# A change to a kernel

A Trainium2 kernel in raw Bass. Each change is traced through the code before it is run; then its result is given, and at the end why.

## The inputs

From the reference program:

~~~python
D_MODEL = 1024
BATCH = 1
SEQ = 512
DEPTH = 1
HG_HEADS = 4
HG_DIM = 128
HG_WIDTH = HG_HEADS * HG_DIM
CHUNK = 64
ATT_Q_HEADS = 8
ATT_KV_HEADS = 2
ATT_HEAD_DIM = 64
ATT_GROUP = ATT_Q_HEADS // ATT_KV_HEADS
ATT_WIDTH = ATT_Q_HEADS * ATT_HEAD_DIM
KV_WIDTH = ATT_KV_HEADS * ATT_HEAD_DIM
WINDOW = 128
BLOCK = 128
NUM_BUCKETS = 32
MAX_DISTANCE = 128
D_FF = 2816
N_MOD = 9
EPS = 1e-6
MIX_WIDTH = HG_WIDTH + ATT_WIDTH
IN_SPLITS = (HG_WIDTH, HG_WIDTH, HG_WIDTH, HG_WIDTH, HG_WIDTH, ATT_WIDTH, KV_WIDTH, KV_WIDTH)
D_IN = sum(IN_SPLITS)
kernel_name = "hybrid_hgrn2_swa_macaron_encoder"
_drawn_inputs = setup_inputs
def setup_inputs(seed: int = 0) -> dict:
    key = jax.random.key(seed)
    ks = jax.random.split(key, 16)
    L, D, F = DEPTH, D_MODEL, D_FF
    nrm = jax.random.normal
    return {
        "x": nrm(ks[0], (BATCH, SEQ, D), jnp.float32),
        "c": nrm(ks[1], (BATCH, D), jnp.float32),
        "w_ada": nrm(ks[2], (L, D, N_MOD * D), jnp.float32) * 0.02,
        "b_ada": nrm(ks[3], (L, N_MOD * D), jnp.float32) * 0.02,
        "norm_g": 1.0 + 0.02 * nrm(ks[4], (L, 3, D), jnp.float32),
        "w_ffn1_in": nrm(ks[5], (L, D, 2 * F), jnp.float32) * D ** -0.5,
        "w_ffn1_out": nrm(ks[6], (L, F, D), jnp.float32) * F ** -0.5,
        "w_ffn2_in": nrm(ks[7], (L, D, 2 * F), jnp.float32) * D ** -0.5,
        "w_ffn2_out": nrm(ks[8], (L, F, D), jnp.float32) * F ** -0.5,
        "w_mix_in": nrm(ks[9], (L, D, D_IN), jnp.float32) * D ** -0.5,
        "w_mix_out": nrm(ks[10], (L, MIX_WIDTH, D), jnp.float32) * MIX_WIDTH ** -0.5,
        "hgrn_lb": nrm(ks[11], (2, L + 1, HG_WIDTH), jnp.float32),
        "hgrn_norm_g": 1.0 + 0.02 * nrm(ks[12], (L, HG_WIDTH), jnp.float32),
        "qk_norm_g": 1.0 + 0.02 * nrm(ks[13], (L, 2, ATT_HEAD_DIM), jnp.float32),
        "attn_sink": 0.5 * nrm(ks[14], (L, ATT_Q_HEADS), jnp.float32),
        "rel_bias": 0.5 * nrm(ks[15], (NUM_BUCKETS, ATT_Q_HEADS), jnp.float32),
    }
def setup_inputs(seed=0):
    import zlib
    import numpy as np
    out = dict(_drawn_inputs(seed))
    spreads = {}
    factors = {'b_ada': 2.725,
     'norm_g': 7.524,
     'hgrn_lb': 4.606,
     'hgrn_norm_g': 8.0,
     'qk_norm_g': 8.0,
     'attn_sink': 8.0,
     'rel_bias': 4.103}
    for name, (base, spread) in spreads.items():
        noise = np.random.default_rng([zlib.crc32(name.encode()), seed]).standard_normal(out[name].shape)
        drawn = base * np.exp(spread * noise) if base else spread * noise
        out[name] = __import__('jax').numpy.asarray(drawn.astype(out[name].dtype))
    for name, factor in factors.items():
        out[name] = (out[name] * factor).astype(out[name].dtype)
    return out
~~~

## The kernel

This version passes the check below. Parts that the changes do not touch are left out, as marked.

~~~python
import math
from contextlib import ExitStack
import concourse.bass as bass
import numpy as np
from concourse import mybir
P = 128
TOK = 512
D = 1024
DT = D // P
TT = TOK // P
FF = 2816
FT = FF // P
FPAIRS = FT // 2
HH = 4
QH, KVH, DH = 8, 2, 64
# ... lines 16 to 20 left out
NB, MAXD = 32, 128
EPS = 1e-6
NEG = -1e30
ROW = 512
BW = 3 * P
# ... lines 26 to 40 left out
Z_AQ, Z_AK, Z_AV, Z_Q, Z_FF, Z_FB, Z_I, Z_G = 0, 4, 5, 6, 10, 14, 18, 22
# ... lines 42 to 49 left out
        half = NB // 2
# ... lines 51 to 68 left out
def build(nc, x, c, w_ada, b_ada, norm_g, w_ffn1_in, w_ffn1_out, w_ffn2_in, w_ffn2_out,
# ... lines 70 to 77 left out
    shear = nc.dram_tensor("bias_shear", [P * (QH * ROW + 1)], f32).ap()
    base = (nc.sbuf_base + 63) // 64 * 64
    top = [base]
    def at(name, shape, dt, offset):
        return nc.alloc_sbuf_tensor_at(name, shape, dt, offset=offset)
    def take(nbytes):
        here = top[0]
        top[0] += (nbytes + 63) // 64 * 64
        return here
    KB = 1024
    TILE = TOK * 4
    xT = at("xT", [P, DT, TOK], f32, take(DT * TILE))
    o_hi = take(DT * TILE)
    o_lo = take(DT * TILE)
# ... lines 92 to 102 stand in the diff
    tot_b = at("tot_b", [P, 1024], f32, o_ada + 16 * KB)
    ident = at("ident", [P, P], f32, take(512))
    ones = at("ones", [P, P], f32, take(512))
    masks = at("masks", [P, LEVELS, P], mybir.dt.uint8, take(1024))
    vec = at("vec", [P, P], f32, take(512))
    modv = at("modv", [P, 9 * DT], f32, take(288))
    cact = at("cact", [P, DT], f32, take(32))
    fac = at("fac", [P, 3, DT], f32, take(96))
# ... lines 111 to 122 left out
    x_nat = at("x_nat", [P, TT, D], f32, region + 64 * KB)
# ... lines 124 to 126 left out
    sq = at("sq", [P, DT, TOK], f32, region)
    tmod = at("tmod", [P, DT, TOK], f32, region + 16 * KB)
    rt = at("rt", [P, TOK], f32, region + 32 * KB)
    rinv = at("rinv", [P, TOK], f32, region + 34 * KB)
# ... lines 131 to 153 left out
    with ctx:
        bank = [ctx.enter_context(nc.psum_tensor(f"bank{i}", [P, TOK], f32)) for i in range(8)]
        def sem(name):
            return ctx.enter_context(nc.semaphore(name))
# ... lines 158 to 164 left out
        raw_ready = [sem("raw_ready0"), sem("raw_ready1")]
        whi_done, wlo_done, stage_done = sem("whi_done"), sem("wlo_done"), sem("stage_done")
        consts_loaded = sem("consts_loaded")
        rows_loaded = sem("rows_loaded")
# ... lines 169 to 186 stand in the diff
        norms = [Norm(r) for r in range(3)]
        x_upd = [sem(f"x_upd{r}") for r in range(3)]
        fac_done = [sem(f"fac_done{r}") for r in range(3)]
        class Ffn:
            def __init__(self, f, n0, w_in, w_out, r):
                self.n0, self.n1, self.r = n0, n0 + 2 * FPAIRS, r
                self.w_in = w_in.rearrange("(k p) m -> p k m", p=P)
# ... lines 194 to 199 stand in the diff
        qk_sqd, qk_ss, qk_rt, qk_rr, qk_bc, qk_n = (sem(n) for n in (
            "qk_sqd", "qk_ss", "qk_rt", "qk_rr", "qk_bc", "qk_n"))
        sel_done = sem("sel_done")
        av_tr, av_cp = sem("av_tr"), sem("av_cp")
        lg_mm, lg_max, lg_neg, lg_exp, lg_snk, lg_den, lg_inv, lg_p = (sem(n) for n in (
            "lg_mm", "lg_max", "lg_neg", "lg_exp", "lg_snk", "lg_den", "lg_inv", "lg_p"))
        p_tr, p_cp, o_mm, o_hid, o_lod = (sem(n) for n in ("p_tr", "p_cp", "o_mm", "o_hid", "o_lod"))
        hg_q, hg_sig, hg_prep, hg_g = sem("hg_q"), sem("hg_sig"), sem("hg_prep"), sem("hg_g")
        hg_qp = sem("hg_qp")
        v_tr, v_act, v_dve = sem("v_tr"), sem("v_act"), sem("v_dve")
# ... lines 210 to 216 left out
        def as_f32(ap):
            return ap.bitcast(f32)
# ... lines 219 to 224 left out
        def unit(u):
            n, j, g = u // QH, u % QH // 2, u % 2
            return n, j, g, j + GRP * g
        UNITS = TT * QH
        def halves(ap, b):
            return ap.rearrange("p (n two b) -> p n two b", two=2, b=b)
# ... lines 231 to 245 stand in the diff
                    sp.dma_start(raw[u][:].rearrange("p (k m) -> p k m", k=DT),
# ... lines 247 to 269 stand in the diff
                    for jj in range(2):
                        for g in range(KVH):
                            col = jj * P + g * DH
                            sp.dma_start(dst[:, :, col:col + DH], wq[:, :, g, 2 * m + jj, :]
                                         ).then_inc(raw_ready[n % 2], 16)
                else:
                    col = 5 * HW_ + AW if m == 2 else (m - 3) * 2 * P
                    sp.dma_start(dst, wmi[:, :, col:col + 2 * P]).then_inc(raw_ready[n % 2], 16)
            for m in range(M_MIXOUT):
                n = N_MIXOUT + m
                slot_free(n)
                dst = raw[n % 2][:].rearrange("p (k m) -> p k m", k=DT)
                wmo = w_mix_out[0][:, 2 * P * m:2 * P * (m + 1)]
                sp.dma_start(dst[:, 0:HH, :], wmo[0:HW_, :].rearrange("(k p) m -> p k m", p=P)
                             ).then_inc(raw_ready[n % 2], 16)
                for g in range(KVH):
# ... lines 286 to 303 stand in the diff
            pool.wait_ge(pool_set, 3)
            nc.gpsimd.memset(relb[NB:NB + 1, :], 1.0).then_inc(pool_set, 1)
# ... lines 306 to 329 stand in the diff
        def _(a):
            sc = nc.scalar
# ... lines 332 to 338 left out
            for half in range(2):
                a.dma_start(rows[R_QKG:R_QKG + 2, half * DH:(half + 1) * DH], qk_norm_g[0]).then_inc(rows_loaded, 16)
            def whi(n, reg=None):
                m = n if reg is None else reg + n
                a.wait_ge(raw_ready[n % 2], raw_value(n) if reg is None else 8 * reg + raw_value(n))
                if n >= 2:
                    a.wait_ge(stage_done, m - 1)
                sc.activation(w_hi[n % 2][:], raw[n % 2][:], ACT.Copy).then_inc(whi_done, 1)
            a.wait_ge(rows_T, 1)
# ... lines 348 to 368 stand in the diff
                                  bias=modv[:, 3 * nm.r * DT + d:3 * nm.r * DT + d + 1]).then_inc(nm.hi, 1)
            norm_stats(norms[0])
            for h in range(QH):
                a.wait_ge(bias_mm, h + 1)
                sc.activation(rowpad[:, h, :], bank[h][:], ACT.Copy).then_inc(rowpad_done, 1)
            a.wait_ge(sink_mm, 1)
            sc.activation(sink_b[:], bank[5][:, 0:QH], ACT.Copy).then_inc(sink_done, 1)
            a.wait_ge(rowpad_done, QH)
            a.dma_start(shear.rearrange("(p e) -> p e", p=P)[:, 0:QH * ROW],
# ... lines 378 to 395 stand in the diff
                with a.Fori(0, (FPAIRS - 3) // 2) as i:
                    for s in range(2):
                        whi(n1 + 2 + s, 2 * i)
                        ahi(2 * i + 2 + s, s)
                if not last:
                    whi(n1 + FPAIRS - 1)
# ... lines 402 to 448 left out
            for u in range(UNITS + 2):
                if u < UNITS:
# ... lines 451 to 453 left out
                    sc.activation(lg[u % 4][:, 0:w * P], lg[u % 4][:, 0:w * P], ACT.Exp,
                                  bias=st[:, 1, u:u + 1], accum_out=st[:, 2, u:u + 1]).then_inc(lg_exp, 1)
                    sc.activation(st[:, 3, u:u + 1], sink_b[:, h:h + 1], ACT.Exp,
                                  bias=st[:, 1, u:u + 1]).then_inc(lg_snk, 1)
# ... lines 458 to 465 left out
            for h in range(HH):
# ... lines 467 to 470 left out
                sc.activation(at1[s][:].rearrange("p s t -> p (s t)"), bank[h][:], ACT.Copy).then_inc(far_act, 1)
# ... lines 472 to 477 left out
            sc.activation(rth[:], bank[4][0:HH, :], ACT.Sqrt, bias=eps_t[0:HH, :], scale=1.0 / P).then_inc(oh_rt, 1)
            for h in range(HH):
                a.wait_ge(oh_m, h + 1)
# ... lines 481 to 492 stand in the diff
        def _(v):
            ve = nc.vector
            def wlo(n, reg=None):
# ... lines 496 to 516 stand in the diff
                return lb_t[:, i, :].rearrange("p (d h) -> p d h", d=2)
            ve.tensor_tensor(dh(0), l0[:, 0], l0[:, 1], ALU.max).then_inc(lb_dve, 1)
            v.wait_ge(lb_dve, 1)
# ... lines 520 to 559 stand in the diff
            ve.reciprocal(lb_t[:, 0, :], lb_t[:, 5, :]).then_inc(lb_dve, 1)
            v.wait_ge(lb_dve, 5)
# ... lines 562 to 616 stand in the diff
                ve.tensor_copy(z[:, 2 * m + 1, :], bank[2 * (m % 2) + 1][:]).then_inc(z_dve, 1)
                wlo(n + 2)
                if m in (7, 9):
# ... lines 620 to 623 left out
                    for h in range(HH):
                        one, low = omlb[:, d * HH + h:d * HH + h + 1], lbv[:, d * HH + h:d * HH + h + 1]
                        ve.tensor_scalar(z[:, zf + h, :], z[:, zf + h, :], one, None, ALU.mult).then_inc(hg_prep, 1)
                        ve.tensor_scalar(gate[d][:, h, :], gate[d][:, h, :], one, low, ALU.mult, ALU.add
# ... lines 628 to 630 left out
                    ve.tensor_tensor(qp[d][:], zt(Z_Q, HH), gate[d][:], ALU.mult).then_inc(hg_qp, 1)
# ... lines 632 to 638 stand in the diff
            ve.reciprocal(rrq[:], rtq[:]).then_inc(qk_rr, 1)
            for j in range(5):
                v.wait_ge(qk_bc, j + 1)
                v.wait_ge(qg_done, 1)
                g = qg8[:] if j < 4 else vec[:, R_QKG + 1:R_QKG + 2]
                ve.scalar_tensor_tensor(z[:, Z_AQ + j, :], z[:, Z_AQ + j, :], g, bank[2 + j % 2][:],
                                        ALU.mult, ALU.mult).then_inc(qk_n, 1)
# ... lines 646 to 741 left out
            for m in range(M_MIXOUT):
                if m < M_MIXOUT - 1:
                    wlo(N_MIXOUT + m + 2)
                v.wait_ge(stage_done, N_MIXOUT + m + 1)
                for cc in range(2):
                    d = 2 * m + cc
                    ve.scalar_tensor_tensor(xT[:, d, :], bank[2 * (m % 2) + cc][:], gates[:, 1, d:d + 1],
# ... lines 749 to 755 stand in the diff
            def three(out_ap, wh, wl, xh, xl, first, last):
# ... lines 757 to 765 stand in the diff
                ins.then_inc(stage_done, 1)
            pe.wait_ge(consts_loaded, 80)
            pe.wait_ge(rows_loaded, 16 * 7)
            te.transpose(bank[0][:, 0:P], rows[:], ident[:]).then_inc(rows_T, 1)
            pe.wait_ge(x_loaded, 16)
            pe.wait_ge(vec_done, 1)
            for d in range(DT):
# ... lines 773 to 799 stand in the diff
                          start=True, stop=True).then_inc(bias_mm, 1)
            pe.wait_ge(rowpad_done, 6)
# ... lines 802 to 853 stand in the diff
                te.transpose(bank[0][:, t * P:(t + 1) * P], z[:, Z_AV, t * P:(t + 1) * P], ident[:])
            ins = None
            for t in range(TT):
                for h in range(HH):
                    ins = te.transpose(bank[4 + t][:, h * P:(h + 1) * P], z[:, Z_I + h, t * P:(t + 1) * P], ident[:])
                    if t == 0 and h == 0:
                        ins.then_inc(av_tr, 1)
                    if h == HH - 1:
                        ins.then_inc(v_tr, 1)
            pe.wait_ge(qk_sqd, 1)
            for j in range(5):
                ins = te.matmul(bank[1][0:10, :], ind_qk[:, 8 - 2 * j:18 - 2 * j], qk_sq[:, j, :],
# ... lines 866 to 873 left out
            def p_transpose(u):
# ... lines 875 to 878 left out
                for i in range(w):
                    ins = te.transpose(bank[4 + u % 2][:, i * P:(i + 1) * P], lg[u % 4][:, i * P:(i + 1) * P], ident[:])
# ... lines 881 to 958 left out
            def values(h):
                pe.wait_ge(far_act, 2 * (h + 1))
                pe.wait_ge(far_dve, h + 1)
                for t in range(TT):
                    for s in range(TT):
# ... lines 964 to 969 left out
                        ins = te.matmul(bank[h][:, t * P:(t + 1) * P], z[:, Z_I + s, h * P:(h + 1) * P], part,
# ... lines 971 to 978 left out
            for h in range(HH):
                pe.wait_ge(o_sqd, h + 1)
                ins = te.matmul(bank[4][0:HH, :], ind_h[:, 3 - h:7 - h], o_sq[:, h, :],
# ... lines 982 to 985 left out
            for h in range(HH):
                te.matmul(bank[(5, 6, 7, 1)[h]][:], ident[0:HH, h:h + 1].to_broadcast([HH, P]), rrh[:],
                          start=True, stop=True).then_inc(oh_bc, 1)
            pe.wait_ge(mx_lo, HH)
            for m in range(M_MIXOUT):
                n = N_MIXOUT + m
                pe.wait_ge(wlo_done, n + 1)
# ... lines 993 to 1005 stand in the diff
    import numpy as _np
# ... lines 1007 to 1020 left out
~~~

## The check

Each version is built for the chip and then run in the instruction-level simulator with its race detector on. The run must end, and the outputs must be finite and agree with the reference within bounds. A version can fail by a data race, a semaphore race, a deadlock, NaN or inf, wrong values, a read of memory that it has not written, or a refusal by the build. The simulator fills memory that was never written with NaN and refuses most reads of bytes that still belong to an earlier tile.

## Change 1, to the kernel above

~~~diff
--- before.py
+++ after.py
@@ -92,11 +92,15 @@
     h_hi = at("h_hi", [P, DT, TOK], f32r, o_hi)
     h_lo = at("h_lo", [P, DT, TOK], f32r, o_lo)
     raw = [at(f"w_raw{s}", [P, 2048], f32, take(8 * KB)) for s in range(2)]
-    w_hi = [at(f"w_hi{s}", [P, 2048], f32r, take(8 * KB)) for s in range(2)]
-    w_lo = [at(f"w_lo{s}", [P, 2048], f32r, take(8 * KB)) for s in range(2)]
+    o_w_hi0, o_w_hi1, o_w_lo0, o_w_lo1 = (take(8 * KB) for _ in range(4))
+    w_hi = [at(f"w_hi{s}", [P, 2048], f32r, o) for s, o in enumerate((o_w_hi0, o_w_hi1))]
+    w_lo = [at(f"w_lo{s}", [P, 2048], f32r, o) for s, o in enumerate((o_w_lo0, o_w_lo1))]
     o_ada = take(20 * KB)
     ada = [at(f"ada{s}", [P, 2, D], f32, o_ada + s * 8 * KB) for s in range(2)]
     ada_acc = at("ada_acc", [P, D], f32, o_ada + 16 * KB)
+    first_ada = ada + [at(f"ada_first{i}", [P, 2, D], f32, o) for i, o in enumerate(
+        (o_hi, o_hi + 8 * KB, o_lo, o_lo + 8 * KB, o_w_hi1, o_w_lo1))]
+    ada_acc2 = at("ada_acc2", [P, 2, D], f32, o_lo + 8 * KB)
     bias = at("bias", [P, QH, BW], f32, o_ada)
     sel_qk = at("sel_qk", [10, 5, P], f32, o_ada + 12 * KB)
     tot_f = at("tot_f", [P, 1024], f32, o_ada + 12 * KB)
@@ -169,18 +173,21 @@
         x_loaded = sem("x_loaded")
         pool_set = sem("pool_set")
         ada_ready = [sem("ada_ready0"), sem("ada_ready1")]
+        first_ready = ada_ready + [sem(f"ada_first_ready{i}") for i in range(6)]
         acc_step, ada_mm, ada_out = sem("acc_step"), sem("ada_mm"), sem("ada_out")
         rows_T, vec_done, cact_done = sem("rows_T"), sem("vec_done"), sem("cact_done")
-        x_tr, xT_act, xT_dve = sem("x_tr"), sem("xT_act"), sem("xT_dve")
+        x_tr, xT_act = sem("x_tr"), sem("xT_act")
         bias_mm, rowpad_done = sem("bias_mm"), sem("rowpad_done")
         bias_stored, bias_loaded = sem("bias_stored"), sem("bias_loaded")
         sink_mm, sink_done = sem("sink_mm"), sem("sink_done")
         lb_dve, lb_exp, qg_done = sem("lb_dve"), sem("lb_exp"), sem("qg_done")
         out_stored = sem("out_stored")
         y_tr, y_done = sem("y_tr"), sem("y_done")
+        FFN_ORDER = (4, 5, 6, 7, 0, 1, 2, 3)
         class Norm:
             def __init__(self, r):
-                self.r, self.bank = r, bank[(0, 0, 4)[r]]
+                self.r, self.bank = r, bank[(0, 4, 4)[r]]
+                self.order = FFN_ORDER if r == 1 else tuple(range(DT))
                 self.sq, self.ss, self.rt = sem(f"n{r}_sq"), sem(f"n{r}_ss"), sem(f"n{r}_rt")
                 self.rinv, self.t = sem(f"n{r}_rinv"), sem(f"n{r}_t")
                 self.hi, self.lo = sem(f"n{r}_hi"), sem(f"n{r}_lo")
@@ -194,6 +201,7 @@
                 self.w_out = w_out.rearrange("(j t p) m -> p j t m", p=P, t=2)
                 self.silu, self.act = sem(f"f{f}_silu"), sem(f"f{f}_act")
                 self.ahi, self.alo = sem(f"f{f}_ahi"), sem(f"f{f}_alo")
+                self.out = sem(f"f{f}_out")
         ffns = [Ffn(1, N_FFN1, w_ffn1_in[0], w_ffn1_out[0], 0),
                 Ffn(2, N_FFN2, w_ffn2_in[0], w_ffn2_out[0], 2)]
         z_act, z_dve = sem("z_act"), sem("z_dve")
@@ -231,15 +239,30 @@
         block = ctx.enter_context(nc.Block())
         @block.sync
         def _(sp):
+            wa = w_ada[0].rearrange("(k p) m -> p k m", p=P)
+            def load_first(v, kk):
+                j = 1 - v
+                sp.dma_start(first_ada[4 * v + kk][:], wa[:, 2 * kk:2 * kk + 2, j * D:(j + 1) * D]
+                             ).then_inc(first_ready[4 * v + kk], 16)
+            def load_ada(v, kk):
+                sp.wait_ge(acc_step, 8 * v + 2 * (kk - 1))
+                sp.dma_start(ada[kk % 2][:], wa[:, 2 * kk:2 * kk + 2, bass.ds(v * D, D)]
+                             ).then_inc(ada_ready[kk % 2], 16)
             sp.dma_start(ident[:], ident_c.ap()).then_inc(consts_loaded, 16)
+            load_first(0, 0)
+            load_first(0, 1)
+            sp.dma_start(x_nat[:], x[0].rearrange("(t p) d -> p t d", p=P)).then_inc(x_loaded, 16)
+            load_first(0, 2)
+            load_first(0, 3)
             sp.dma_start(sink_r[:], attn_sink).then_inc(consts_loaded, 16)
             sp.dma_start(table[:], table_c.ap()).then_inc(consts_loaded, 16)
             sp.dma_start(masks[:], masks_c.ap()).then_inc(consts_loaded, 16)
             sp.dma_start(relb[0:NB, :], rel_bias).then_inc(consts_loaded, 16)
-            sp.dma_start(x_nat[:], x[0].rearrange("(t p) d -> p t d", p=P)).then_inc(x_loaded, 16)
+            for kk in range(4):
+                load_first(1, kk)
             def slot_free(n):
                 sp.wait_ge(wlo_done, n - 1)
-            def load_ffn(f):
+            def load_ffn(f, with_ada):
                 def load_in(i, u, free=True):
                     if free:
                         slot_free(f.n0 + 2 * i + u)
@@ -247,23 +270,44 @@
                                  f.w_in[:, :, bass.ds(u * FF + i * (2 * P), 2 * P)]).then_inc(raw_ready[u], 16)
                 load_in(0, 0, f.n0 > 0)
                 load_in(0, 1, f.n0 > 0)
-                with sp.Fori(1, FPAIRS) as i:
-                    load_in(i, 0)
-                    load_in(i, 1)
+                if with_ada:
+                    with sp.Fori(0, (FPAIRS - 1) // 2) as i:
+                        for q in range(2):
+                            for u in range(2):
+                                load_ada(i + 2, 2 * q + u)
+                                load_in(2 * i + (q + 1), u)
+                else:
+                    with sp.Fori(1, FPAIRS) as i:
+                        load_in(i, 0)
+                        load_in(i, 1)
                 def load_out(j, s):
-                    slot_free(f.n1 + j)
+                    slot_free(j + f.n1)
                     sp.dma_start(raw[s][:].rearrange("p (t m) -> p t m", t=2),
                                  f.w_out[:, bass.ds(j, 1), :, :].rearrange("p o t m -> p (o t) m")
                                  ).then_inc(raw_ready[s], 16)
                 load_out(0, 0)
-                with sp.Fori(0, (FPAIRS - 1) // 2) as i:
-                    load_out(2 * i + 1, 1)
-                    load_out(2 * i + 2, 0)
-            load_ffn(ffns[0])
+                load_out(1, 1)
+                if with_ada:
+                    with sp.Fori(0, 2) as i:
+                        for q in range(4):
+                            load_ada(i + 7, q)
+                            load_out(4 * i + (2 + q), q % 2)
+                    load_out(FPAIRS - 1, 0)
+                else:
+                    with sp.Fori(1, FPAIRS // 2) as i:
+                        load_out(2 * i, 0)
+                        load_out(2 * i + 1, 1)
+                    load_out(FPAIRS - 1, 0)
+            load_ffn(ffns[0], True)
             wmi = w_mix_in[0].rearrange("(k p) m -> p k m", p=P)
             wq = wmi[:, :, 5 * HW_:5 * HW_ + AW].rearrange("p k (g j d) -> p k g j d", g=KVH, j=GRP)
             for m in range(M_MIXIN):
                 n = N_MIXIN + m
+                if m == 2:
+                    sp.wait_ge(bias_stored, 16)
+                    sp.wait_ge(ada_mm, 8)
+                    sp.dma_start(bias[:], shear[P - 1:P - 1 + P * QH * ROW]
+                                 .rearrange("(p h j) -> p h j", h=QH, j=ROW)[:, :, 0:BW]).then_inc(bias_loaded, 16)
                 slot_free(n)
                 dst = raw[n % 2][:].rearrange("p (k m) -> p k m", k=DT)
                 if m < 2:
@@ -286,18 +330,14 @@
                     src = wmo[HW_ + g * GRP * DH:HW_ + (g + 1) * GRP * DH, :]
                     sp.dma_start(dst[g * DH:(g + 1) * DH, HH:DT, :],
                                  src.rearrange("(j d) m -> d j m", d=DH)).then_inc(raw_ready[n % 2], 16)
-            load_ffn(ffns[1])
-            for half in range(2):
-                sp.wait_ge(y_done, 4 * (half + 1))
+            load_ffn(ffns[1], False)
+            for q, half in enumerate((1, 0)):
+                sp.wait_ge(y_done, 4 * (q + 1))
                 sp.dma_start(out[0].rearrange("(t p) d -> p t d", p=P)[:, :, half * 512:(half + 1) * 512],
                              y[:, :, half * 512:(half + 1) * 512]).then_inc(out_stored, 16)
             sp.wait_ge(out_stored, 32)
         @block.gpsimd
         def _(pool):
-            wa = w_ada[0].rearrange("(k p) m -> p k m", p=P)
-            def load_ada(j, kk):
-                pool.dma_start(ada[kk % 2][:], wa[:, 2 * kk:2 * kk + 2, bass.ds(j * D, D)]
-                               ).then_inc(ada_ready[kk % 2], 16)
             nc.gpsimd.memset(rows[:], 0.0).then_inc(pool_set, 1)
             nc.gpsimd.memset(ones[:], 1.0).then_inc(pool_set, 1)
             nc.gpsimd.memset(eps_t[:], EPS).then_inc(pool_set, 1)
@@ -306,24 +346,11 @@
             pool.wait_ge(pool_set, 4)
             nc.gpsimd.memset(ind_qk[:], 0.0).then_inc(pool_set, 1)
             nc.gpsimd.memset(ind_h[:], 0.0).then_inc(pool_set, 1)
-            load_ada(0, 0)
-            load_ada(0, 1)
             pool.wait_ge(pool_set, 6)
             nc.gpsimd.memset(ind_qk[0:DH, 8:9], 1.0).then_inc(pool_set, 1)
             nc.gpsimd.memset(ind_qk[DH:P, 9:10], 1.0).then_inc(pool_set, 1)
             pool.wait_ge(pool_set, 8)
             nc.gpsimd.memset(ind_h[:, 3:4], 1.0).then_inc(pool_set, 1)
-            for kk in range(2, 4):
-                pool.wait_ge(acc_step, 2 * (kk - 1))
-                load_ada(0, kk)
-            with pool.Fori(1, 9) as j:
-                for kk in range(4):
-                    pool.wait_ge(acc_step, 8 * j + 2 * (kk - 1))
-                    load_ada(j, kk)
-            pool.wait_ge(bias_stored, 16)
-            pool.wait_ge(ada_mm, 9)
-            pool.dma_start(bias[:], shear[P - 1:P - 1 + P * QH * ROW]
-                           .rearrange("(p h j) -> p h j", h=QH, j=ROW)[:, :, 0:BW]).then_inc(bias_loaded, 16)
             pool.wait_ge(lg_mm, UNITS)
             nc.gpsimd.memset(a_diag[:], 0.0).then_inc(a_zero, 1)
         @block.scalar
@@ -348,21 +375,21 @@
             sc.activation(vec[:], bank[0][:, 0:P], ACT.Copy).then_inc(vec_done, 1)
             a.wait_ge(vec_done, 1)
             sc.activation(cact[:], vec[:, R_C:R_C + DT], ACT.Silu).then_inc(cact_done, 1)
-            whi(0)
-            whi(1)
-            for d in range(0, DT, 2):
+            for d in range(DT):
                 a.wait_ge(x_tr, d + 1)
                 sc.activation(xT[:, d, :], bank[d][:], ACT.Copy).then_inc(xT_act, 1)
-            def norm_stats(nm):
-                for d in range(DT):
-                    if nm.r:
-                        a.wait_ge(x_upd[nm.r - 1], d + 1)
-                    else:
-                        a.wait_ge(xT_dve if d % 2 else xT_act, d // 2 + 1)
-                    sc.activation(sq[:, d, :], xT[:, d, :], ACT.Square).then_inc(nm.sq, 1)
+            def norm_square(nm, q):
+                a.wait_ge(x_upd[nm.r - 1] if nm.r else xT_act, q + 1)
+                d = nm.order[q]
+                sc.activation(sq[:, d, :], xT[:, d, :], ACT.Square).then_inc(nm.sq, 1)
+            def norm_stats(nm, q0=0):
+                for q in range(q0, DT):
+                    norm_square(nm, q)
                 a.wait_ge(nm.ss, 1)
                 sc.activation(rt[:], nm.bank[:], ACT.Sqrt, bias=eps_t[:], scale=1.0 / D).then_inc(nm.rt, 1)
             def norm_hi(nm):
+                if nm.r == 0:
+                    a.wait_ge(ada_out, 2)
                 for d in range(DT):
                     a.wait_ge(nm.t, d + 1)
                     sc.activation(h_hi[:, d, :], tmod[:, d, :], ACT.Identity,
@@ -378,18 +405,22 @@
                         rowpad[:].rearrange("p h j -> p (h j)")).then_inc(bias_stored, 16)
             a.wait_ge(lb_dve, 3)
             sc.activation(lb_t[:, 3:5, :], lb_t[:, 1:3, :], ACT.Exp).then_inc(lb_exp, 1)
+            whi(0)
             norm_hi(norms[0])
+            a.wait_ge(acc_step, 16)
+            whi(1)
             a.wait_ge(bias_stored, 16)
             def ffn_act(f, last):
+                a.sem_inc(f.silu, 1)
                 with a.Fori(0, FPAIRS) as i:
                     whi(f.n0 + 2, 2 * i)
-                    a.wait_ge(f.act, i)
+                    a.wait_ge(f.act, i + 1)
                     sc.activation(sil[:, 0, :], bank[0][:], ACT.Silu)
                     sc.activation(sil[:, 1, :], bank[1][:], ACT.Silu).then_inc(f.silu, 1)
                     whi(f.n0 + 3, 2 * i)
                 def ahi(j, s):
                     sc.activation(a_hi[s][:], act[:, bass.ds(2 * j, 2), :], ACT.Copy).then_inc(f.ahi, 1)
-                a.wait_ge(f.act, FPAIRS)
+                a.wait_ge(f.act, FPAIRS + 1)
                 ahi(0, 0)
                 ahi(1, 1)
                 n1 = f.n1
@@ -481,12 +512,14 @@
                 sc.activation(h_hi[:, h, :], z[:, Z_Q + h, :], ACT.Copy).then_inc(mx_hi, 1)
             for m in range(M_MIXOUT - 1):
                 whi(N_MIXOUT + m + 2)
-            norm_stats(norms[2])
+                norm_square(norms[2], 2 * m)
+                norm_square(norms[2], 2 * m + 1)
+            norm_stats(norms[2], DT - 2)
             norm_hi(norms[2])
             whi(N_FFN2 + 1)
             ffn_act(ffns[1], True)
-            for d in range(DT):
-                a.wait_ge(y_tr, d + 1)
+            for q, d in enumerate(FFN_ORDER):
+                a.wait_ge(y_tr, q + 1)
                 sc.activation(y[:, :, d * P:(d + 1) * P], bank[d][:].rearrange("p (t q) -> p t q", q=P),
                               ACT.Copy).then_inc(y_done, 1)
         @block.vector
@@ -496,21 +529,22 @@
                 v.wait_ge(whi_done, n + 1 if reg is None else reg + (n + 1))
                 ve.tensor_tensor(w_lo[n % 2][:], raw[n % 2][:], as_f32(w_hi[n % 2][:]), ALU.subtract
                                  ).then_inc(wlo_done, 1)
-            def ada_chunk(j, kk):
-                v.wait_ge(ada_ready[kk % 2], 32 * j + (16 * (kk // 2) + 16))
+            def ada_chunk(vec_no, kk, acc, chunk=None):
+                if chunk is None:
+                    chunk = ada[kk % 2]
+                    v.wait_ge(ada_ready[kk % 2], 32 * vec_no + (16 * (kk // 2) - 32))
                 for t in range(2):
                     k = 2 * kk + t
                     if k == 0:
-                        ins = ve.tensor_scalar(ada_acc[:], ada[0][:, 0, :], cact[:, 0:1], None, ALU.mult)
+                        ins = ve.tensor_scalar(acc, chunk[:, 0, :], cact[:, 0:1], None, ALU.mult)
                     else:
-                        v.wait_ge(acc_step, 8 * j + k)
-                        ins = ve.scalar_tensor_tensor(ada_acc[:], ada[kk % 2][:, t, :], cact[:, k:k + 1],
-                                                      ada_acc[:], ALU.mult, ALU.add)
+                        v.wait_ge(acc_step, 8 * vec_no + k)
+                        ins = ve.scalar_tensor_tensor(acc, chunk[:, t, :], cact[:, k:k + 1], acc, ALU.mult, ALU.add)
                     ins.then_inc(acc_step, 1)
-            def ada_finish(j):
-                v.wait_ge(ada_mm, j + 1)
-                ve.tensor_tensor(modv[:, bass.ds(j * DT, DT)], bank[4][:, 0:DT], vec[:, bass.ds(j * DT, DT)],
-                                 ALU.add).then_inc(ada_out, 1)
+            def ada_finish(vec_no, j, n=1):
+                v.wait_ge(ada_mm, vec_no + 1)
+                ve.tensor_tensor(modv[:, bass.ds(j * DT, n * DT)], bank[3 + n][:, 0:n * DT],
+                                 vec[:, bass.ds(j * DT, n * DT)], ALU.add).then_inc(ada_out, 1)
             v.wait_ge(cact_done, 1)
             l0 = vec[:, R_LB:R_LB + 16].rearrange("p (d l h) -> p l d h", d=2, l=2)
             def dh(i):
@@ -520,40 +554,53 @@
             ve.tensor_tensor(dh(1), l0[:, 0], dh(0), ALU.subtract).then_inc(lb_dve, 1)
             ve.tensor_tensor(dh(2), l0[:, 1], dh(0), ALU.subtract).then_inc(lb_dve, 1)
             ve.tensor_scalar(qg8[:], vec[:, R_QKG:R_QKG + 1], DH ** -0.5, None, ALU.mult).then_inc(qg_done, 1)
-            for j in range(2):
-                for kk in range(4):
-                    ada_chunk(j, kk)
-                if j == 0:
-                    for d in range(1, DT, 2):
-                        v.wait_ge(x_tr, d + 1)
-                        ve.tensor_copy(xT[:, d, :], bank[d][:]).then_inc(xT_dve, 1)
-                ada_finish(j)
-            wlo(0)
-            wlo(1)
             def factor(r, vectors):
                 v.wait_ge(ada_out, vectors)
                 ve.scalar_tensor_tensor(fac[:, r, :], modv[:, (3 * r + 1) * DT:(3 * r + 2) * DT], 1.0,
                                         vec[:, R_NORMG + r * DT:R_NORMG + (r + 1) * DT], ALU.add, ALU.mult
                                         ).then_inc(fac_done[r], 1)
             def branch_gate(r):
-                v.wait_ge(ada_out, 9)
                 ve.tensor_scalar(gates[:, r, :], modv[:, (3 * r + 2) * DT:(3 * r + 3) * DT],
                                  1.0 if r == 1 else 0.5, None, ALU.mult).then_inc(fac_done[r], 1)
-            def norm_dve(nm):
+            def norm_root(nm):
                 v.wait_ge(nm.rt, 1)
                 ve.reciprocal(rinv[:], rt[:]).then_inc(nm.rinv, 1)
                 v.wait_ge(nm.rinv, 1)
                 v.wait_ge(fac_done[nm.r], 1)
+            def norm_t(nm, d):
+                ve.scalar_tensor_tensor(tmod[:, d, :], xT[:, d, :], fac[:, nm.r, d:d + 1], rinv[:],
+                                        ALU.mult, ALU.mult).then_inc(nm.t, 1)
+            def norm_lo(nm, d):
+                v.wait_ge(nm.hi, d + 1)
+                ve.scalar_tensor_tensor(h_lo[:, d, :], tmod[:, d, :],
+                                        modv[:, 3 * nm.r * DT + d:3 * nm.r * DT + d + 1],
+                                        as_f32(h_hi[:, d, :]), ALU.add, ALU.subtract).then_inc(nm.lo, 1)
+            def norm_dve(nm):
+                norm_root(nm)
+                norm_t(nm, 0)
+                norm_t(nm, 1)
                 for d in range(DT):
-                    ve.scalar_tensor_tensor(tmod[:, d, :], xT[:, d, :], fac[:, nm.r, d:d + 1], rinv[:],
-                                            ALU.mult, ALU.mult).then_inc(nm.t, 1)
-                for d in range(DT):
-                    v.wait_ge(nm.hi, d + 1)
-                    ve.scalar_tensor_tensor(h_lo[:, d, :], tmod[:, d, :],
-                                            modv[:, 3 * nm.r * DT + d:3 * nm.r * DT + d + 1],
-                                            as_f32(h_hi[:, d, :]), ALU.add, ALU.subtract).then_inc(nm.lo, 1)
-            factor(0, 2)
-            norm_dve(norms[0])
+                    norm_lo(nm, d)
+                    if d + 2 < DT:
+                        norm_t(nm, d + 2)
+            for kk in range(4):
+                v.wait_ge(first_ready[kk], 16)
+                ada_chunk(0, kk, ada_acc[:], first_ada[kk])
+            ada_finish(0, 1)
+            factor(0, 1)
+            for kk in range(4):
+                v.wait_ge(first_ready[4 + kk], 16)
+                ada_chunk(1, kk, ada_acc[:], first_ada[4 + kk])
+                if kk == 1:
+                    norm_root(norms[0])
+                if kk >= 1:
+                    for d in range((0, 0, 2, 5)[kk], (0, 2, 5, 8)[kk]):
+                        norm_t(norms[0], d)
+            ada_finish(1, 0)
+            wlo(0)
+            for d in range(DT):
+                norm_lo(norms[0], d)
+            wlo(1)
             v.wait_ge(lb_exp, 1)
             ve.tensor_tensor(lb_t[:, 5, :], lb_t[:, 3, :], lb_t[:, 4, :], ALU.add).then_inc(lb_dve, 1)
             v.wait_ge(lb_dve, 4)
@@ -562,55 +609,78 @@
             ve.tensor_tensor(lbv, lb_t[:, 3, :], lb_t[:, 0, :], ALU.mult).then_inc(lb_dve, 1)
             v.wait_ge(lb_dve, 6)
             ve.tensor_scalar(omlb, lbv, -1.0, 1.0, ALU.mult, ALU.add).then_inc(lb_dve, 1)
-            def ffn_dve(f, n_ada, last):
-                def pair(i, with_ada):
+            def ffn_dve(f, with_ada, last):
+                v.sem_inc(f.act, 1)
+                def pair(i, vec_no=None, q=0):
                     wlo(f.n0 + 2, 2 * i)
-                    if with_ada:
-                        ada_chunk(i + 2, 0)
-                        ada_chunk(i + 2, 1)
-                    v.wait_ge(f.silu, i + 1)
+                    if vec_no is not None:
+                        ada_chunk(vec_no, 2 * q, ada_acc[:])
+                    v.wait_ge(f.silu, i + 2)
                     v.wait_ge(stage_done, 2 * i + (f.n0 + 2))
                     for cc in range(2):
                         ins = ve.tensor_tensor(act[:, bass.ds(2 * i + cc, 1), :].rearrange("p o t -> p (o t)"),
                                                sil[:, cc, :], bank[2 + cc][:], ALU.mult)
                     ins.then_inc(f.act, 1)
                     wlo(f.n0 + 3, 2 * i)
-                    if with_ada:
-                        ada_chunk(i + 2, 2)
-                        ada_chunk(i + 2, 3)
-                        ada_finish(i + 2)
-                if n_ada:
-                    with v.Fori(0, n_ada) as i:
-                        pair(i, True)
-                with v.Fori(n_ada, FPAIRS) as i:
-                    pair(i, False)
+                    if vec_no is not None:
+                        ada_chunk(vec_no, 2 * q + 1, ada_acc[:])
+                if with_ada:
+                    with v.Fori(0, (FPAIRS - 1) // 2) as i:
+                        pair(2 * i, i + 2, 0)
+                        pair(2 * i + 1, i + 2, 1)
+                        ada_finish(i + 2, i + 2)
+                    pair(FPAIRS - 1)
+                else:
+                    with v.Fori(0, FPAIRS) as i:
+                        pair(i)
                 def alo(j, s):
                     v.wait_ge(f.ahi, j + 1)
                     ve.tensor_tensor(a_lo[s][:], act[:, bass.ds(2 * j, 2), :], as_f32(a_hi[s][:]), ALU.subtract
                                      ).then_inc(f.alo, 1)
                 alo(0, 0)
                 alo(1, 1)
-                with v.Fori(0, (FPAIRS - 3) // 2) as i:
-                    for s in range(2):
-                        wlo(f.n1 + 2 + s, 2 * i)
-                        alo(2 * i + 2 + s, s)
+                if with_ada:
+                    with v.Fori(0, 2) as i:
+                        for q in range(4):
+                            wlo(f.n1 + 2 + q, 4 * i)
+                            alo(4 * i + (2 + q), q % 2)
+                            ada_chunk(i + 7, q, ada_acc2[:, bass.ds(i, 1), :].rearrange("p o m -> p (o m)"))
+                else:
+                    with v.Fori(0, (FPAIRS - 3) // 2) as i:
+                        for s in range(2):
+                            wlo(f.n1 + 2 + s, 2 * i)
+                            alo(2 * i + 2 + s, s)
                 wlo(f.n1 + FPAIRS - 1)
                 alo(FPAIRS - 1, 0)
                 if not last:
                     wlo(f.n1 + FPAIRS)
-                if n_ada:
+                if with_ada:
+                    v.wait_ge(ada_out, 7)
                     branch_gate(0)
-                    for r in (1, 2):
-                        factor(r, 9)
-                        branch_gate(r)
-                v.wait_ge(stage_done, f.n1 + FPAIRS)
+                    factor(1, 7)
+                    branch_gate(1)
                 v.wait_ge(fac_done[f.r], 2)
-                for d in range(DT):
+                for q, d in enumerate(FFN_ORDER):
+                    if q < DT - 1:
+                        v.wait_ge(f.out, q + 1)
+                    else:
+                        v.wait_ge(stage_done, f.n1 + FPAIRS)
                     ve.scalar_tensor_tensor(xT[:, d, :], bank[d][:], gates[:, f.r, d:d + 1], xT[:, d, :],
                                             ALU.mult, ALU.add).then_inc(x_upd[f.r], 1)
-            ffn_dve(ffns[0], 7, False)
-            norm_dve(norms[1])
+            ffn_dve(ffns[0], True, False)
+            norm_root(norms[1])
+            norm_t(norms[1], 0)
+            norm_t(norms[1], 1)
+            for d in range(DT):
+                if d == 4:
+                    v.wait_ge(ada_mm, 8)
+                norm_lo(norms[1], d)
+                if d + 2 < DT:
+                    norm_t(norms[1], d + 2)
             wlo(N_MIXIN + 1)
+            ada_finish(7, 7, 2)
+            factor(2, 8)
+            branch_gate(2)
             for m in range(M_MIXIN):
                 n = N_MIXIN + m
                 v.wait_ge(stage_done, n + 1)
@@ -632,7 +702,7 @@
             v.wait_ge(v_tr, TT)
             for t in range(1, TT, 2):
                 ve.tensor_copy(z[:, Z_I + t, :], bank[4 + t][:]).then_inc(v_dve, 1)
-            v.wait_ge(ada_mm, 9)
+            v.wait_ge(ada_mm, 8)
             ve.tensor_copy(sel_qk[:].rearrange("p j (g d) -> p (j g) d", g=2),
                            ident[0:10, 0:10].unsqueeze(2).to_broadcast([10, 10, DH])).then_inc(sel_done, 1)
             v.wait_ge(qk_rt, 1)
@@ -749,7 +819,7 @@
                                             xT[:, d, :], ALU.mult, ALU.add).then_inc(x_upd[1], 1)
             norm_dve(norms[2])
             wlo(N_FFN2 + 1)
-            ffn_dve(ffns[1], 0, True)
+            ffn_dve(ffns[1], False, True)
         @block.tensor
         def _(pe):
             te = nc.tensor
@@ -757,9 +827,11 @@
                 te.matmul(out_ap, wh, xh, start=first, stop=False)
                 te.matmul(out_ap, wh, xl, start=False, stop=False)
                 return te.matmul(out_ap, wl, xh, start=False, stop=last)
-            def stage_k8(s, banks):
+            def stage_k8(s, banks, h_ready=None):
                 for cc in range(2):
                     for k in range(DT):
+                        if h_ready is not None and cc == 0:
+                            pe.wait_ge(h_ready, k + 1)
                         col = k * 2 * P + cc * P
                         ins = three(banks[cc][:], w_hi[s][:, col:col + P], w_lo[s][:, col:col + P],
                                     h_hi[:, k, :], h_lo[:, k, :], k == 0, k == DT - 1)
@@ -773,27 +845,28 @@
                 for t in range(TT):
                     ins = te.transpose(bank[d][:, t * P:(t + 1) * P], x_nat[:, t, d * P:(d + 1) * P], ident[:])
                 ins.then_inc(x_tr, 1)
-            def ada_sum(j):
-                pe.wait_ge(acc_step, 8 * j + 8)
-                pe.wait_ge(ada_out, j)
+            def ada_sum(vec_no):
+                pe.wait_ge(acc_step, 8 * vec_no + 8)
+                if not (isinstance(vec_no, int) and vec_no == 0):
+                    pe.wait_ge(ada_out, vec_no)
                 for t in range(DT):
                     ins = te.matmul(bank[4][:, t:t + 1], ada_acc[:, t * P:(t + 1) * P], ones[:, 0:1],
                                     start=True, stop=True)
                 ins.then_inc(ada_mm, 1)
             pe.wait_ge(pool_set, 9)
-            pe.wait_ge(xT_act, 3)
+            def norm_sum(nm, q):
+                pe.wait_ge(nm.sq, q + 1)
+                ins = te.matmul(nm.bank[:], ones[:], sq[:, nm.order[q], :], start=(q == 0), stop=(q == DT - 1))
+                if q == DT - 1:
+                    ins.then_inc(nm.ss, 1)
+            for q in range(DT):
+                norm_sum(norms[0], q)
+            pe.wait_ge(xT_act, 5)
             ada_sum(0)
-            def norm_sum(nm):
-                for d in range(DT):
-                    pe.wait_ge(nm.sq, d + 1)
-                    ins = te.matmul(nm.bank[:], ones[:], sq[:, d, :], start=(d == 0), stop=(d == DT - 1))
-                ins.then_inc(nm.ss, 1)
-            norm_sum(norms[0])
             for h in range(QH):
                 if h == 0:
                     pe.wait_ge(norms[0].rt, 1)
-                    pe.wait_ge(xT_act, 4)
-                    pe.wait_ge(xT_dve, 4)
+                    pe.wait_ge(xT_act, DT)
                 if h == 4:
                     pe.wait_ge(ada_out, 1)
                 te.matmul(bank[h][:], relb[:, h:h + 1].to_broadcast([NB + 1, P]), table[:],
@@ -802,52 +875,70 @@
             te.matmul(bank[5][:, 0:QH], ones[0:1, :], sink_r[:], start=True, stop=True).then_inc(sink_mm, 1)
             ada_sum(1)
             pe.wait_ge(rowpad_done, QH)
-            def ffn_pe(f, n_ada):
-                pe.wait_ge(norms[f.r].lo, DT)
-                def pair(i, with_ada):
+            def ffn_pe(f, with_ada, between):
+                def pair(i):
                     pe.wait_ge(wlo_done, 2 * i + (f.n0 + 1))
-                    pe.wait_ge(f.silu, i)
+                    pe.wait_ge(f.silu, i + 1)
                     stage_k8(0, (bank[0], bank[1]))
+                    up(i)
+                def up(i):
                     pe.wait_ge(wlo_done, 2 * i + (f.n0 + 2))
-                    pe.wait_ge(f.act, i)
+                    pe.wait_ge(f.act, i + 1)
                     stage_k8(1, (bank[2], bank[3]))
-                    if with_ada:
+                pe.wait_ge(wlo_done, f.n0 + 1)
+                pe.wait_ge(f.silu, 1)
+                stage_k8(0, (bank[0], bank[1]), norms[f.r].lo)
+                up(0)
+                if with_ada:
+                    pair(1)
+                    ada_sum(2)
+                    with pe.Fori(1, (FPAIRS - 1) // 2) as i:
+                        pair(2 * i)
+                        pair(2 * i + 1)
                         ada_sum(i + 2)
-                if n_ada:
-                    with pe.Fori(0, n_ada) as i:
-                        pair(i, True)
-                with pe.Fori(n_ada, FPAIRS) as i:
-                    pair(i, False)
-                if n_ada:
-                    pe.wait_ge(ada_out, 9)
+                    pair(FPAIRS - 1)
+                    pe.wait_ge(ada_out, 7)
+                else:
+                    with pe.Fori(1, FPAIRS) as i:
+                        pair(i)
                 def out_stage(j, s, first=False, last=False):
                     pe.wait_ge(wlo_done, j + (f.n1 + 1))
                     pe.wait_ge(f.alo, j + 1)
-                    for d in (4, 5, 6, 7, 0, 1, 2, 3):
+                    for q, d in enumerate(FFN_ORDER):
                         if first and d == 0:
-                            pe.wait_ge(f.silu, FPAIRS)
-                            pe.wait_ge(f.act, FPAIRS)
+                            pe.wait_ge(f.silu, FPAIRS + 1)
+                            pe.wait_ge(f.act, FPAIRS + 1)
                         for t in range(2):
                             col = t * D + d * P
                             ins = three(bank[d][:], w_hi[s][:, col:col + P], w_lo[s][:, col:col + P],
                                         a_hi[s][:, t, :], a_lo[s][:, t, :], first and t == 0, last and t == 1)
-                    ins.then_inc(stage_done, 1)
+                        if q == DT - 1:
+                            ins.then_inc(stage_done, 1)
+                        elif last:
+                            ins.then_inc(f.out, 1)
+                        if last and q >= 3:
+                            between(q - 3)
                 out_stage(0, 0, first=True)
                 with pe.Fori(0, (FPAIRS - 3) // 2) as i:
                     out_stage(2 * i + 1, 1)
                     out_stage(2 * i + 2, 0)
                 out_stage(FPAIRS - 2, 1)
                 out_stage(FPAIRS - 1, 0, last=True)
-            ffn_pe(ffns[0], 7)
-            norm_sum(norms[1])
-            pe.wait_ge(norms[1].lo, DT)
+                for q in range(DT - 3, DT):
+                    between(q)
+            ffn_pe(ffns[0], True, lambda q: norm_sum(norms[1], q))
+            pe.wait_ge(acc_step, 72)
+            for t in range(2 * DT):
+                ins = te.matmul(bank[5][:, t:t + 1], ada_acc2[:, t // DT, t % DT * P:(t % DT + 1) * P], ones[:, 0:1],
+                                start=True, stop=True)
+            ins.then_inc(ada_mm, 1)
             for m in range(M_MIXIN):
                 n = N_MIXIN + m
                 pe.wait_ge(wlo_done, n + 1)
                 if m >= 2:
                     pe.wait_ge(z_act, m - 1)
                     pe.wait_ge(z_dve, m - 1)
-                stage_k8(n % 2, (bank[2 * (m % 2)], bank[2 * (m % 2) + 1]))
+                stage_k8(n % 2, (bank[2 * (m % 2)], bank[2 * (m % 2) + 1]), norms[1].lo if m == 0 else None)
             pe.wait_ge(z_act, M_MIXIN)
             pe.wait_ge(z_dve, M_MIXIN)
             for t in range(TT):
@@ -993,13 +1084,18 @@
                 if m >= 2:
                     pe.wait_ge(x_upd[1], 2 * (m - 1))
                 stage_k8(n % 2, (bank[2 * (m % 2)], bank[2 * (m % 2) + 1]))
-            norm_sum(norms[2])
-            ffn_pe(ffns[1], 0)
-            for d in range(DT):
-                pe.wait_ge(x_upd[2], d + 1)
+                if m:
+                    norm_sum(norms[2], 2 * m - 2)
+                    norm_sum(norms[2], 2 * m - 1)
+            norm_sum(norms[2], DT - 2)
+            norm_sum(norms[2], DT - 1)
+            def output(q):
+                d = FFN_ORDER[q]
+                pe.wait_ge(x_upd[2], q + 1)
                 for t in range(TT):
                     ins = te.transpose(bank[d][:, t * P:(t + 1) * P], xT[:, d, t * P:(t + 1) * P], ident[:])
                 ins.then_inc(y_tr, 1)
+            ffn_pe(ffns[1], False, output)
 _INS = ["x", "c", "w_ada", "b_ada", "norm_g", "w_ffn1_in", "w_ffn1_out", "w_ffn2_in", "w_ffn2_out",
         "w_mix_in", "w_mix_out", "hgrn_lb", "hgrn_norm_g", "qk_norm_g", "attn_sink", "rel_bias"]
 def kernel(**inputs):
~~~

### Trace

1. Hunks in order.
- Layout: `w_hi`/`w_lo` keep their offsets. `first_ada` adds six 8 KB views on `o_hi`, `o_lo`, `o_w_hi1`, `o_w_lo1`. `ada_acc2` sits at `o_lo + 8 KB`.
- Semaphores: six more ready semaphores and `f.out`; `xT_dve` goes. Norm 1 sums in bank 4, in `FFN_ORDER`.
- SP: takes over all ada loads and the bias load; the output halves swap.
- Pool: loses its DMAs.
- ACT: all eight xT copies, `whi(0)`/`whi(1)` later, `norm_square` split, `sem_inc` on silu.
- DVE: vector order 1, 0, 2..8, interleaved norms, early x updates.
- PE: per-k waits in `stage_k8`, `between`, one 16-column sum into bank 5.

2. Is each vector put in its own place? `j = 1 - v` makes v=0 load column block 1, finished by `ada_finish(0, 1)`. v=1 loads block 0, finished by `ada_finish(1, 0)`. `factor(0, 1)` needs only block 1. `norm_hi` adds block 0 and waits `ada_out, 2`, since `nm.t` no longer implies it. `norm_lo` waits `nm.hi`, which follows that wait.

3. Ready values. `ada_ready[0]` gets 16 from `first_ready[0]`. Vector 2 kk=0 waits 64-32=32, kk=2 waits 48, vector 3 kk=0 waits 64, vector 8 kk=2 waits 240. Per parity that is one first load plus two for each of seven vectors: 15·16=240. Is a buffer refilled too soon? `load_ada(v, kk)` waits `8v+2(kk-1)`. For kk=2 that is 8v+2, the end of chunk 0; for kk=0 it is 8v-2, the end of chunk 2 of v-1; for v=2 that is 14, past steps 1 to 4. Each refill therefore also follows the previous wait on its semaphore.

4. Borrowed bytes. `h_hi` held vector 0 chunks 2 and 3; ACT writes it after `ada_out, 2`. `h_lo` held vector 1 chunks 0 and 1; DVE writes it after `ada_finish(1, 0)` waited `ada_mm, 2`, hence acc_step 16. `w_hi1` is written by `whi(1)` after `a.wait_ge(acc_step, 16)`, and `w_lo1` by `wlo(1)` after that. `whi(0)`/`wlo(0)` use unborrowed slots.

5. Start-up banks. Norm 0 sums into bank 0 after `nm.sq` 1, which follows `xT_act`. `ada_sum(0)` writes bank 4 after `xT_act, 5`, exactly d=4. Bias h=0 waits `rt` and `xT_act, DT`; h=4 waits `ada_out, 1`. `ada_sum(1)` follows `rowpad_done, 6`. Could DVE's `norm_root` inside vector 1 block a needed step? It needs `rt`, which needs only ACT squares and PE sums that precede `ada_sum(0)`. The t ranges are 0-1, 2-4, 5-7: all eight.

6. FFN1 input loop. `sem_inc` gives silu and act a base of 1. PE pair i waits silu i+1, met by the Silu of i-1; DVE waits i+2, met by the Silu of i; ACT waits act i+1. The first output stage waits 12, which is 1+11. The increment comes from the same engine ahead of its later ones, so no count is met by the wrong party. It is a sequencer instruction and proves no completion of its engine's earlier compute that the engine has not waited for, but no buffer release rests on it: banks 0 to 3 are already freed by `rowpad_done, QH`, or in FFN2 by the chain from x updates to squares to sums.

7. Can SP's single ordered queue deadlock? i=0: `load_ada(2,0)` needs 14, `load_in(1,0)` needs wlo_done 1, `load_ada(2,1)` 16, `load_in(1,1)` 2. `load_ada(2,2)` needs 18, from chunk (2,0) after `wlo(2)`, whose raw load is already issued. `load_ada(2,3)` needs 20, after `wlo(3)`, also issued. A middle trip repeats this shift by two stages. The last trip, i=4, reaches vector 6 and `load_in(10)`. PE runs pairs 0, 1, `ada_sum(2)`, then i=1..4 gives sums 3..6, then pair 10: ada_mm and ada_out both reach 7.

8. Output loop. SP: j=0, 1, then 4i+2+q = 2..9, then 10. `load_ada(7,2)` needs 58, produced after `wlo(24)` from `load_out(2)`, already issued. `load_ada(8,0)` needs 62, after `wlo(26)` from `load_out(4)`, issued. The non-ada variant covers 2..9 by pairs, then 10. Slot parity agrees with q%2.

9. `ada_acc2` overlays `h_lo` d=4..7. First write: DVE passed `stage_done` 22 in pair 10, so every input stage has read `h_lo`. Last read: the 16 matmuls, ada_mm 8. DVE waits `ada_mm, 8` at d==4, and PE reaches that sum without needing norms[1].lo. `bank[3 + 2]` is bank 5, and modv 56..71 receives blocks 7 and 8. `factor(2, 8)` then waits for them.

10. Last output stage of FFN1. f.out reaches q+1 for q=0..6, and d=3 uses stage_done 33. `between(0)` runs after q=3: it waits sq 1, thus x_upd 1, thus f.out 1. No cycle: DVE's preceding `wlo(33)` needs stage_done 32 only. Norm 1 writes bank 4 after DVE read it. Bank 5 is written after sq 8. Where ACT calls `norm_stats(norms[1])` is left out; the printed DVE order puts `wlo(N_MIXIN + 1)` after the norm.

11. Early squares write `sq` while PE still reads `a_hi[0]`, `a_lo[0]` of stage j=10, and early y copies do so in FFN2. The offsets of a_hi, a_lo and y are left out, so no overlap can be shown. If `act` overlays `sq`, its last reader alo(10) precedes x_upd 1.

12. Mix-out. ACT squares 0..5 in the loop, then 6 and 7. PE sums 2m-2, 2m-1 for m=1..3, then 6, 7, in bank 4, while stages use banks 0-3. The first square follows stage_done 47, so mixer reads are finished by `mx_lo`. `whi(50)` waits stage 49, independent of later sums. The loop has no cycle.

13. Bias load: SP at m==2 waits `ada_mm, 8`, so all ada reads are done before bytes 0..12 KB are replaced; `sel_qk` waits the same value. PE needs no stage m=2 data to reach 8.

14. Output: `output(q)` transposes into bank `FFN_ORDER[q]` after its x_upd. The first four are d=4..7, so y_done 4 covers half 1, which SP stores first.

15. Weighing: every printed count and reuse closes. The riskiest new access is `ada_acc2` over `h_lo`, closed by `stage_done` 22 before and `v.wait_ge(ada_mm, 8)` after. What is left is the unseen placement of a_hi, a_lo and y against the early writes, where an overlap would be a data race. The forecast is that the version passes.

Verdict before the run: it passes the check (chance of passing: 86 in 100).

### Result

The version passed the check.

## Why change 1 passed

A near version read memory that it had not written, or went out of bounds:

~~~text
RuntimeError: Attempt to read data for sbuf tensor modv_76 (id: 33) accessed memory that's uninitialized
~~~

From that version to this one:

~~~diff
--- before.py
+++ after.py
@@ -379,11 +379,16 @@
                 a.wait_ge(x_tr, d + 1)
                 sc.activation(xT[:, d, :], bank[d][:], ACT.Copy).then_inc(xT_act, 1)
-            def norm_stats(nm):
-                for q, d in enumerate(nm.order):
-                    a.wait_ge(x_upd[nm.r - 1] if nm.r else xT_act, q + 1)
-                    sc.activation(sq[:, d, :], xT[:, d, :], ACT.Square).then_inc(nm.sq, 1)
+            def norm_square(nm, q):
+                a.wait_ge(x_upd[nm.r - 1] if nm.r else xT_act, q + 1)
+                d = nm.order[q]
+                sc.activation(sq[:, d, :], xT[:, d, :], ACT.Square).then_inc(nm.sq, 1)
+            def norm_stats(nm, q0=0):
+                for q in range(q0, DT):
+                    norm_square(nm, q)
                 a.wait_ge(nm.ss, 1)
                 sc.activation(rt[:], nm.bank[:], ACT.Sqrt, bias=eps_t[:], scale=1.0 / D).then_inc(nm.rt, 1)
             def norm_hi(nm):
+                if nm.r == 0:
+                    a.wait_ge(ada_out, 2)
                 for d in range(DT):
                     a.wait_ge(nm.t, d + 1)
@@ -508,5 +513,7 @@
             for m in range(M_MIXOUT - 1):
                 whi(N_MIXOUT + m + 2)
-            norm_stats(norms[2])
+                norm_square(norms[2], 2 * m)
+                norm_square(norms[2], 2 * m + 1)
+            norm_stats(norms[2], DT - 2)
             norm_hi(norms[2])
             whi(N_FFN2 + 1)
~~~

The change most easily breaks at the shift rows of norm 0. Before it, `factor(0, 2)` waited for both first vectors ahead of `norm_dve(norms[0])`, so every `nm.t` increment implied that `modv` block 0 was written. Now the scale vector comes first: `factor(0, 1)` needs only `ada_finish(0, 1)`, and all eight `norm_t` calls run inside the second vector's chunks, ahead of `ada_finish(1, 0)`. `nm.t` can therefore reach 8 while `modv[:, 0:8]` is still unwritten, yet `norm_hi` reads exactly those columns as `bias=`.

`a.wait_ge(ada_out, 2)` restores the order. `ada_out` is raised once by each `ada_finish`, so 2 means that block 0 is written. DVE's own read in `norm_lo` waits for `nm.hi`, which follows that wait.

The near version lacks this wait; its other differing lines regroup and move the squares, so that ACT no longer waits for a mix-out stage that PE issues behind sums of squares not yet made. Its message names `modv` as uninitialized but not the reader. The reader is very likely the ACT bias, since `factor(0, 1)` reads only block 1 after `ada_out` 1. The rule comes from the code and the message: a semaphore count does not cover what its producer issues after that increment. On a chip ACT could likewise take stale `modv` bytes and give wrong `h_hi`; not run.

The trace in hindsight. The forecast was right. Step 2 decided it: it saw that `norm_hi` waits for `ada_out` 2 "since `nm.t` no longer implies it", and step 5 gave the ranges 0-1, 2-4, 5-7 that put every `norm_t` ahead of `ada_finish(1, 0)`. Step 15 named `ada_acc2` over `h_lo` as the riskiest access; that reuse does close, but the near run failed at `modv`. Steps 10 and 11 rested partly on left-out lines: the place of `norm_stats(norms[1])` and the offsets of `a_hi`, `a_lo` and `y`. The pass settles both for the simulator: no race or hang was found there.

To carry over. When one semaphore has implied a second operand's readiness only through the producer's order, and a change moves that producer ahead of the operand's write, check that each reader of the operand now waits for the write itself or for something that follows such a wait, as `norm_lo` does with `nm.hi`.
